# Re-laid front load, rescheduled first query projection, padded split-operand tiles, and reordered final transposes

A Trainium2 kernel in Tile, reviewed for correctness before it was run.

## The reference

~~~python
import jax, jax.numpy as jnp
from jax import lax
import numpy as np
D_MODEL = 1024
BATCH = 1
SEQ = 256
DEPTH = 1
N_META = 16
N_HEADS = 8
HEAD_DIM = 128
ATTN_WIDTH = N_HEADS * HEAD_DIM
N_IDX_HEADS = 8
IDX_DIM = 64
TOPK_MAX = 256
CONV_WIDTH = D_MODEL
CONV_K = 3
D_FF = ((8 * D_MODEL // 3 + 255) // 256) * 256
Q_BLOCK = 128
EPS = 1e-6
IDX_SCALE = (N_IDX_HEADS ** -0.5) * (IDX_DIM ** -0.5)
_PROJ_SIZES = [ATTN_WIDTH, ATTN_WIDTH, ATTN_WIDTH,
               N_IDX_HEADS * IDX_DIM, IDX_DIM, N_IDX_HEADS,
               CONV_WIDTH, CONV_WIDTH, CONV_WIDTH,
               D_MODEL, D_MODEL]
PROJ_WIDTH = int(sum(_PROJ_SIZES))
PROJ_SPLITS = [int(s) for s in np.cumsum(_PROJ_SIZES)[:-1]]
kernel_name = "hybrid_dsa_shortconv_gated_block"
def rmsnorm(x, g):
    xf = x.astype(jnp.float32)
    y = xf * lax.rsqrt(jnp.mean(xf * xf, axis=-1, keepdims=True) + EPS)
    return (y * g.astype(jnp.float32)).astype(x.dtype)
def dsa_attention(q, k, v, q_idx, k_idx, w_idx):
    b, l = q.shape[0], q.shape[1]
    topk = min(TOPK_MAX, l // 4)
    n_blk = -(-l // Q_BLOCK)
    lp = n_blk * Q_BLOCK
    def pad(a):
        return jnp.pad(a, [(0, 0), (0, lp - l)] + [(0, 0)] * (a.ndim - 2))
    q, k, v, q_idx, k_idx, w_idx = (pad(a) for a in (q, k, v, q_idx, k_idx, w_idx))
    key_pos = jnp.arange(lp)
    def to_blocks(a):
        return jnp.moveaxis(a.reshape((b, n_blk, Q_BLOCK) + a.shape[2:]), 1, 0)
    def one_block(args):
        q_b, qi_b, w_b, start = args
        q_pos = start + jnp.arange(Q_BLOCK)
        visible = key_pos[None, :] <= q_pos[:, None]
        rel = jax.nn.relu(jnp.einsum('bthd,bsd->bths', qi_b, k_idx).astype(jnp.float32))
        score = jnp.einsum('bths,bth->bts', rel, w_b.astype(jnp.float32) * IDX_SCALE)
        score = jnp.where(visible[None], score, -jnp.inf)
        _, sel = lax.top_k(score, topk)
        k_sel = jax.vmap(lambda kb, ib: kb[ib])(k, sel)
        v_sel = jax.vmap(lambda vb, ib: vb[ib])(v, sel)
        valid = sel <= q_pos[None, :, None]
        logits = jnp.einsum('bthd,btkhd->bthk', q_b, k_sel).astype(jnp.float32) * (HEAD_DIM ** -0.5)
        logits = jnp.where(valid[:, :, None, :], logits, -jnp.inf)
        p = jax.nn.softmax(logits, axis=-1).astype(v_sel.dtype)
        return jnp.einsum('bthk,btkhd->bthd', p, v_sel)
    starts = jnp.arange(n_blk) * Q_BLOCK
    out = lax.map(one_block, (to_blocks(q), to_blocks(q_idx), to_blocks(w_idx), starts))
    out = jnp.moveaxis(out, 0, 1).reshape(b, lp, N_HEADS, HEAD_DIM)
    return out[:, :l]
def short_conv(u, w):
    return lax.conv_general_dilated(
        u, w[:, None, :].astype(u.dtype), window_strides=(1,), padding=[(CONV_K - 1, 0)],
        dimension_numbers=('NWC', 'WIO', 'NWC'), feature_group_count=u.shape[-1])
def setup_inputs(seed: int = 0) -> dict:
    key = jax.random.key(seed)
    ks = jax.random.split(key, 16)
    f32 = jnp.float32
    nrm = lambda k, shape, scale: (jax.random.normal(k, shape, f32) * scale)
    gain = lambda k: 1.0 + 0.02 * jax.random.normal(k, (DEPTH, D_MODEL), f32)
    return {
        "x": nrm(ks[0], (BATCH, SEQ, D_MODEL), 1.0),
        "meta_tokens": nrm(ks[1], (N_META, D_MODEL), 1.0),
        "norm_mix_g": gain(ks[2]),
        "w_in": nrm(ks[3], (DEPTH, D_MODEL, PROJ_WIDTH), D_MODEL ** -0.5),
        "w_attn_out": nrm(ks[4], (DEPTH, ATTN_WIDTH, D_MODEL), ATTN_WIDTH ** -0.5),
        "conv_w": nrm(ks[5], (DEPTH, CONV_K, CONV_WIDTH), CONV_K ** -0.5),
        "w_conv_out": nrm(ks[6], (DEPTH, CONV_WIDTH, D_MODEL), CONV_WIDTH ** -0.5),
        "w_out": nrm(ks[7], (DEPTH, D_MODEL, D_MODEL), D_MODEL ** -0.5),
        "norm_ffn_g": gain(ks[8]),
        "w_gate": nrm(ks[9], (DEPTH, D_MODEL, D_FF), D_MODEL ** -0.5),
        "w_up": nrm(ks[10], (DEPTH, D_MODEL, D_FF), D_MODEL ** -0.5),
        "w_down": nrm(ks[11], (DEPTH, D_FF, D_MODEL), D_FF ** -0.5),
        "norm_final_g": 1.0 + 0.02 * jax.random.normal(ks[12], (D_MODEL,), f32),
    }
def reference(x, meta_tokens, norm_mix_g, w_in, w_attn_out, conv_w, w_conv_out, w_out,
              norm_ffn_g, w_gate, w_up, w_down, norm_final_g):
    b = x.shape[0]
    meta = jnp.broadcast_to(meta_tokens[None].astype(x.dtype), (b, N_META, x.shape[-1]))
    h = jnp.concatenate([meta, x], axis=1)
    l = h.shape[1]
    for i in range(DEPTH):
        a = rmsnorm(h, norm_mix_g[i])
        proj = a @ w_in[i]
        q, k, v, qi, ki, wi, cu, cb, cc, ga, gb = jnp.split(proj, PROJ_SPLITS, axis=-1)
        y_attn = dsa_attention(q.reshape(b, l, N_HEADS, HEAD_DIM),
                               k.reshape(b, l, N_HEADS, HEAD_DIM),
                               v.reshape(b, l, N_HEADS, HEAD_DIM),
                               qi.reshape(b, l, N_IDX_HEADS, IDX_DIM), ki, wi)
        y_attn = y_attn.reshape(b, l, ATTN_WIDTH) @ w_attn_out[i]
        y_conv = (cb * short_conv(cc * cu, conv_w[i])) @ w_conv_out[i]
        mixed = jax.nn.sigmoid(ga) * y_attn + jax.nn.sigmoid(gb) * y_conv
        h = h + mixed @ w_out[i]
        f = rmsnorm(h, norm_ffn_g[i])
        h = h + (jax.nn.silu(f @ w_gate[i]) * (f @ w_up[i])) @ w_down[i]
    out = rmsnorm(h, norm_final_g)
    return out[:, N_META:]
_drawn_inputs = setup_inputs
def setup_inputs(seed=0):
    import zlib
    import numpy as np
    out = dict(_drawn_inputs(seed))
    spreads = {}
    factors = {'norm_ffn_g': 4.514, 'norm_final_g': 2.888}
    for name, (base, spread) in spreads.items():
        noise = np.random.default_rng([zlib.crc32(name.encode()), seed]).standard_normal(out[name].shape)
        drawn = base * np.exp(spread * noise) if base else spread * noise
        out[name] = __import__('jax').numpy.asarray(drawn.astype(out[name].dtype))
    for name, factor in factors.items():
        out[name] = (out[name] * factor).astype(out[name].dtype)
    return out
~~~

## The kernel before

This version passed the check below.

~~~python
from contextlib import ExitStack
import numpy as np
import concourse.bacc as bacc
import concourse.bass as bass
import concourse.tile as tile
from concourse import mybir
from concourse.bass_utils import run_bass_kernel_spmd
from concourse.masks import make_identity
F32 = mybir.dt.float32
R = mybir.dt.float32r
AF = mybir.ActivationFunctionType
OP = mybir.AluOpType
P = 128
D = 1024
KT = D // P
S = 256
META = 16
L = S + META
H = 8
HD = 128
NI = 8
DI = 64
TOPK = min(256, L // 4)
FF = 2816
NF = FF // P
EPS = 1e-6
IDX_SCALE = (NI ** -0.5) * (DI ** -0.5)
SCALE = HD ** -0.5
NEG = -3e38
BIAS = -1e30
SEEN = (P + META, L)
OFF = (0, P + META)
RAW = 7
HIS = 7
LOS = 6
AHEAD = 4
WARM = 4
QI = 4
WQ = QI * P
WIDE = WQ + L + 8
FIRST = [(1, 2), (2, 3), (3, 4), (4, 6), (6, 8)]
def unit_order():
    units = [("qi", j) for j in range(QI)] + [("ki", 0)]
    for j in range(KT):
        units += [("cc", j), ("cu", j), ("cb", j)]
    for h in range(H):
        units += [("k", h), ("q", h), ("v", h)]
    units += [("ga", 0), ("gb", 0), ("co", 0), ("ga", 1), ("gb", 1), ("co", 1), ("ao", 0), ("ao", 1)]
    for j in range(2, KT):
        units += [("ga", j), ("gb", j), ("co", j), ("ao", j)]
    units += [("wo", j) for j in range(KT)]
    for j in range(NF):
        units += [("gate", j), ("up", j)]
    units += [("down", j) for j in range(NF)]
    return units
UNITS = unit_order()
def program(nc, tc, front, by_token, weights, out):
    ctx = ExitStack()
    pool = lambda name, bufs: ctx.enter_context(tc.tile_pool(name=name, bufs=bufs))
    one = pool("one", 1)
    two = pool("two", 2)
    three = pool("three", 3)
    ring = pool("ring", 12)
    raws = pool("raws", RAW - QI)
    his = pool("his", HIS)
    los = pool("los", LOS)
    acc = ctx.enter_context(tc.tile_pool(name="acc", bufs=4, space=bass.MemoryType.PSUM))
    misc = ctx.enter_context(tc.tile_pool(name="misc", bufs=4, space=bass.MemoryType.PSUM))
    ctx.enter_context(tc.manual_schedule())
    act = nc.scalar.activation
    mm = nc.tensor.matmul
    V = nc.vector
    G = nc.gpsimd
    def bank():
        return acc.tile([P, 512], F32, name="acc")
    def side():
        return misc.tile([P, 512], F32, name="misc")
    def temp(n=L):
        t = ring.tile([P, L], F32, name="temp")
        return t[:, 0:n]
    class Pair:
        def __init__(self, where, shape, name):
            self.hi = where.tile(shape, R, name=name + "_hi")
            self.lo = where.tile(shape, R, name=name + "_lo")
    class Twin:
        def __init__(self, where, n, name):
            self.both = where.tile([P, KT, 2, n], R, name=name)
            self.hi, self.lo = self.both[:, :, 0], self.both[:, :, 1]
        def pair(self, k, c0):
            return self.both[:, k, :, c0:c0 + S]
        def high(self, k, c0):
            return self.hi[:, k, c0:c0 + S]
    class Apart:
        def __init__(self, where, name):
            self.both = where.tile([P, 2, KT, S], R, name=name)
            self.hi, self.lo = self.both[:, 0], self.both[:, 1]
        def pair(self, k, c0):
            return self.both[:, :, k]
        def high(self, k, c0):
            return self.hi[:, k]
    class Quarters:
        def __init__(self, where, name):
            self.both = where.tile([P, KT, 4, P + META // 2], R, name=name)
            self.hi, self.lo = self.both[:, :, 0:2, 0:P], self.both[:, :, 2:4, 0:P]
        def pair(self, k, c0):
            return self.both[:, k, :, 0:P]
        def high(self, k, c0):
            return self.hi[:, k]
    in_two = lambda w: w.rearrange("p (e c) -> p e c", e=2)
    raw = {}
    high = {}
    got = {}
    state = {"dma": 0, "hi": 0, "lo": 0}
    pending = []
    def flush():
        while pending:
            pending.pop(0)()
    def split(hi, lo, src, now=False):
        act(hi, src, AF.Copy)
        low = lambda: V.tensor_sub(lo, src, hi.bitcast(F32))
        if now:
            low()
        else:
            pending.append(low)
    def load_to(n):
        while state["dma"] < min(n, len(UNITS)):
            i = state["dma"]
            slot = i % RAW
            if slot < QI:
                raw[i] = strips[:, 2 * slot:2 * slot + 2]
            else:
                raw[i] = raws.tile([P, 2, WQ], F32, name="raw")
            nc.sync.dma_start(raw[i], weights[i - QI].rearrange("p (e c) -> p e c", e=2))
            state["dma"] += 1
    def high_to(n):
        while state["hi"] < min(n, len(UNITS)):
            i = state["hi"]
            high[i] = his.tile([P, D], R, name="whi")
            act(in_two(high[i]), raw[i], AF.Copy)
            state["hi"] += 1
    def split_to(n):
        high_to(n)
        while state["lo"] < min(n, len(UNITS)):
            i = state["lo"]
            lo = los.tile([P, D], R, name="wlo")
            V.tensor_sub(in_two(lo), raw.pop(i), in_two(high[i].bitcast(F32)))
            got[i] = (high.pop(i), lo)
            state["lo"] += 1
            load_to(i + 1 + RAW)
    def ahead(i):
        n = min(AHEAD, i - QI)
        split_to(i + 1 + n)
        high_to(i + 2 + n)
        flush()
    ones = one.tile([P, 1], F32, name="ones")
    V.memset(ones, 1.0)
    act(temp(1), ones, AF.Copy)
    stacks = [(one.tile([64 + META, P], R, name=f"vm{b}"), one.tile([64 + META, S], R, name=f"pm{b}")) for b in range(2)]
    half = one.tile([P, 3], F32, name="half")
    V.memset(half, -0.5)
    first_in = one.tile([P, KT, WIDE], F32, name="front")
    half_q = WQ // 2
    for c in (slice(half_q, WIDE), slice(0, half_q)):
        nc.sync.dma_start(first_in[:, 0, c], front[:, 0, c])
    for a, b in FIRST:
        nc.sync.dma_start(first_in[:, a:b], front[:, a:b])
    strips = first_in[:, :, 0:WQ]
    h_all = first_in[:, :, WQ:WQ + L]
    hT = h_all[:, :, META:L]
    g_mix, g_ffn, g_fin, cw = ([first_in[:, k, WQ + L + i:WQ + L + i + n] for k in range(KT)]
                               for i, n in ((0, 1), (1, 1), (2, 1), (3, 3)))
    zeros = temp(S)
    G.memset(zeros, 0.0)
    for pair in stacks:
        for t in pair:
            act(t, zeros[0:64 + META, 0:t.shape[1]], AF.Copy)
    state["dma"] = QI
    load_to(QI + 2)
    x_all = one.tile([P, 3, D], F32, name="big0")
    nc.sync.dma_start(x_all[0:META, 2], by_token[0:META])
    for t in range(2):
        nc.sync.dma_start(x_all[:, t], by_token[META + t * P:META + t * P + P])
    load_to(RAW)
    mean = one.tile([P, 3], F32, name="mean")
    steep = one.tile([P, 2, 2], F32, name="steep")
    V.memset(mean, 1.0)
    ident = one.tile([P, P], F32, name="ident")
    make_identity(nc, ident)
    def warm(n):
        o = bank()
        for _ in range(n):
            mm(o[:, 0:S], nc.const_aps.tensor(1.0, [P, P], F32), nc.const_aps.tensor(1.0, [P, S], F32), start=True, stop=True)
    ALL = [(0, META), (META, P), (META + P, P)]
    B = [(0, P), (P, P)]
    def token_sums(parts, groups, where=bank):
        o = [where() for _ in groups]
        for t, (c0, n) in enumerate(groups):
            for i, sq in enumerate(parts):
                mm(o[t][0:n, 0:1], sq[:, c0:c0 + n], ones, start=i == 0, stop=i == len(parts) - 1)
        return o
    def inverse_rms(o, r):
        V.tensor_scalar(r, o[:, 0:1], 1.0 / D, EPS, op0=OP.mult, op1=OP.add)
        G.tensor_tensor(r, r, half[:, 0:1], OP.pow)
    def spread(r, groups, where=side):
        o = where()
        for i, (c0, n) in enumerate(groups):
            nc.tensor.transpose(o[:, c0:c0 + n], r[0:n, i:i + 1].to_broadcast([n, P]), ident[0:n, 0:n])
        return o
    uT = Twin(one, L, "aT")
    rstd = one.tile([P, L], F32, name="rstd")
    rstd2 = one.tile([P, L], F32, name="rstd2")
    def three_passes(o, wh, wl, xh, xl, first, last):
        mm(o, wh, xh, start=first, stop=False)
        mm(o, wh, xl, start=False, stop=False)
        mm(o, wl, xh, start=False, stop=last)
    def narrow(i, src, c0=0, midway=None):
        n = src.hi.shape[2]
        o = bank()[:, 0:n - c0]
        hi, lo = got.pop(i)
        w = lambda k: slice(k * P, k * P + P)
        for k in range(KT):
            if midway and k == KT // 2:
                midway()
            xh, xl = src.hi[:, k, c0:n], src.lo[:, k, c0:n]
            three_passes(o, hi[:, w(k)], lo[:, w(k)], xh, xl, k == 0, k == KT - 1)
        return o
    def halves(o):
        return o.rearrange("p (h c) -> p h c", h=2)
    def accumulate(h, o):
        V.tensor_tensor(h, h, o[:, 0:S], OP.add)
        if o.shape[1] > S:
            V.tensor_tensor(h, h, o[:, S:2 * S], OP.add)
    def total(o):
        t = temp(S)
        act(t, o[:, S:2 * S], AF.Copy)
        V.tensor_tensor(t, o[:, 0:S], t, OP.add)
        return t
    def into(o, x):
        return o.rearrange("p (h c) -> p h c", h=x.shape[1]) if len(x.shape) == 3 else o
    def wide_high(o, w, src, k, c0, **kw):
        x = src.pair(k, c0)
        mm(into(o, x), w, x, **kw)
    def wide_low(o, w, src, k, c0, **kw):
        x = src.high(k, c0)
        mm(into(o[:, 0:S], x), w, x, **kw)
    def product(i, src, c0=0, midway=None):
        o = bank()
        hi, lo = got.pop(i)
        w = lambda k: slice(k * P, k * P + P)
        for k in range(KT - 1):
            if midway and k == KT // 2:
                midway()
            wide_high(o, hi[:, w(k)], src, k, c0, start=k == 0, stop=False)
            wide_low(o, lo[:, w(k)], src, k, c0, start=False, stop=False)
        k = KT - 1
        wide_low(o, lo[:, w(k)], src, k, c0, start=False, stop=False)
        wide_high(o, hi[:, w(k)], src, k, c0, start=False, stop=True)
        return o
    bias = one.tile([P, OFF[1] + L], F32, name="bias")
    qi = one.tile([P, NI, S], R, name="big2")
    scratch = one.tile([P, 2, OFF[1] + L], F32, name="scratch")
    sc, work = scratch[:, 0], scratch[:, 1]
    wsc = one.tile([P, 2, NI], F32, name="wsc")
    ki = Pair(one, [P, L], "ki")
    def indexer_keys(o):
        k = temp(L)[0:DI]
        V.tensor_tensor(k, o[0:DI], rstd[0:DI], OP.mult)
        act(ki.hi[0:DI], k, AF.Copy)
        act(ki.hi[DI:P], k, AF.Copy)
        V.tensor_sub(ki.lo[0:DI], k, ki.hi[0:DI].bitcast(F32))
        act(ki.lo[DI:P], ki.lo[0:DI].bitcast(F32), AF.Copy)
        wT = temp(S)
        rows = slice(DI, DI + NI)
        V.scalar_tensor_tensor(wT[rows], o[rows, META:L], IDX_SCALE, rstd2[rows, META:L], op0=OP.mult, op1=OP.mult)
        return wT[rows]
    def indexer_weights(wT):
        rows = slice(DI, DI + NI)
        o = side()
        for t in range(2):
            nc.tensor.transpose(o[:, t * NI:t * NI + NI], wT[:, t * P:t * P + P], ident[rows, rows])
        V.tensor_copy(wsc.rearrange("p t n -> p (t n)"), o[:, 0:2 * NI])
    def indexer_queries(o, j):
        rows = [(slice(e * DI, e * DI + DI), slice(DI - e * DI, P - e * DI)) for e in range(2)]
        for e, (mine, other) in enumerate(rows):
            act(qi[mine, 2 * j + e], o[mine, 0:S], AF.Copy)
        for e, (mine, other) in enumerate(rows):
            V.tensor_sub(qi[other, 2 * j + e], o[mine, 0:S], qi[mine, 2 * j + e].bitcast(F32))
    def scores(t, head):
        n = SEEN[t]
        o = side()
        c = slice(t * P, t * P + P)
        mm(o[:, 0:n], qi[:, head, c], ki.hi[:, 0:n], start=True, stop=False)
        mm(o[:, 0:n], qi[:, head, c], ki.lo[:, 0:n], start=False, stop=True)
        r = temp(n)
        act(r, o[:, 0:n], AF.Relu)
        s = sc[:, OFF[t]:OFF[t] + n]
        w = wsc[:, t, head:head + 1]
        if head == 0:
            V.tensor_scalar(s, r, w, None, op0=OP.mult)
        else:
            V.scalar_tensor_tensor(s, r, w, s, op0=OP.mult, op1=OP.add)
    def causal(t):
        s = sc[:, OFF[t] + SEEN[t] - P:OFF[t] + SEEN[t]]
        G.affine_select(s, s, [[-1, P]], OP.is_ge, NEG, base=0, channel_multiplier=1)
    def topk_steps(t):
        cols = slice(OFF[t], OFF[t] + SEEN[t])
        s, w, b = sc[:, cols], work[:, cols], bias[:, cols]
        rounds = -(-TOPK // 8)
        cur = s
        for i in range(rounds):
            m8 = ring.tile([P, 8], F32, name="m8")
            V.max(m8, cur)
            left = TOPK - i * 8
            if left < 8:
                V.memset(m8[:, left:8], NEG)
            V.match_replace(w, m8, cur, NEG)
            cur = w
            yield
        V.tensor_tensor(b, w, s, OP.is_equal)
        act(b, b, AF.Copy, scale=BIAS)
        yield
    keep = {}
    def later(tag):
        if tag not in keep:
            keep[tag] = Apart(one, tag)
        return keep[tag]
    yT = lambda: later("big0")
    attn = lambda: later("big1")
    mix = lambda: later("big2")
    steps = []
    tasks = [(t, head) for t in range(2) for head in range(NI)]
    def conv_gate(o):
        t = temp(S + 2)
        act(t, o, AF.Copy)
        G.tensor_tensor(t, t, rstd2[:, META - 2:L], OP.mult)
        keep["cc"] = t
    def conv_in(j, cu):
        u = temp(S + 2)
        V.tensor_tensor(u, cu, keep.pop("cc"), OP.mult)
        taps = [temp(S) for _ in range(3)]
        for i, t in enumerate(taps):
            act(t, u[:, i:S + i], AF.Copy, scale=cw[j][:, i:i + 1])
        c = taps[0]
        G.tensor_tensor(c, c, taps[1], OP.add)
        G.tensor_tensor(c, c, taps[2], OP.add)
        G.tensor_tensor(c, c, rstd[:, META:L], OP.mult)
        keep["conv"] = c
    def conv_out(j, cb):
        c = keep.pop("conv")
        def gated():
            V.tensor_tensor(c, c, cb, OP.mult)
            split(yT().hi[:, j], yT().lo[:, j], c)
        keep["gated"] = gated
    def logits():
        k, q = keep["k"], keep["q"]
        o = side()
        for t in range(2):
            c = slice(t * P, t * P + P)
            three_passes(o[:, OFF[t]:OFF[t] + SEEN[t]], q.hi[:, c], q.lo[:, c], k.hi[:, 0:SEEN[t]], k.lo[:, 0:SEEN[t]],
                         True, True)
        p = three.tile([P, OFF[1] + L], F32, name="p")
        mx = ring.tile([P, 2], F32, name="mx")
        sm = ring.tile([P, 2], F32, name="sm")
        for t in range(2):
            cols = slice(OFF[t], OFF[t] + SEEN[t])
            V.tensor_tensor_reduce(p[:, cols], o[:, cols], bias[:, cols], 1.0, NEG, OP.add, OP.max, mx[:, t:t + 1])
        V.tensor_tensor(mx, mx, steep[:, 0], OP.mult)
        for t in range(2):
            cols = slice(OFF[t], OFF[t] + SEEN[t])
            act(p[:, cols], p[:, cols], AF.Exp, bias=mx[:, t:t + 1], scale=steep[:, 1, t:t + 1], accum_out=sm[:, t:t + 1])
        keep["p"], keep["sm"] = p, sm
    def normalise():
        p, sm = keep["p"], keep["sm"]
        V.reciprocal(sm, sm)
        for t in range(2):
            cols = slice(OFF[t], OFF[t] + SEEN[t])
            V.tensor_scalar(p[:, cols], p[:, cols], sm[:, t:t + 1], None, op0=OP.mult)
    def values(h):
        vT = keep.pop("vT")
        o = side()
        nc.tensor.transpose(o[:, 0:P], vT[:, META:META + P], ident)
        nc.tensor.transpose(o[:, P:2 * P], vT[:, META + P:L], ident)
        nc.tensor.transpose(o[0:META, 2 * P:3 * P], vT[:, 0:META], ident)
        v = Pair(two, [P, 2 * P], "v")
        vm = stacks[h % 2][0]
        om = o[0:META, 2 * P:3 * P]
        scaled = [(v.hi[:, t * P:t * P + P], v.lo[:, t * P:t * P + P], o[:, t * P:t * P + P], mean[:, t + 1:t + 2])
                  for t in range(2)]
        meta = mean[0:META, 0:1]
        scaled.append((vm[0:META], vm[64:64 + META], om, meta))
        for hi, _, src, r in scaled:
            act(hi, src, AF.Copy, scale=r)
        act(vm[32:32 + META], om, AF.Copy, scale=meta)
        def low():
            for hi, lo, src, r in scaled:
                V.scalar_tensor_tensor(lo, src, r, hi.bitcast(F32), op0=OP.mult, op1=OP.subtract)
        pending.append(low)
        keep["v"] = v
    def turned(h):
        p = keep.pop("p")
        o = side()
        for i, c in enumerate((META, OFF[1] + META, OFF[1] + META + P)):
            nc.tensor.transpose(o[:, i * P:i * P + P], p[:, c:c + P], ident)
        om = side()
        for t in range(2):
            nc.tensor.transpose(om[0:META, t * P:t * P + P], p[:, OFF[t]:OFF[t] + META], ident)
        pt = two.tile([P, 2, 3 * P], R, name="pt")
        pm = stacks[h % 2][1]
        split(pt[:, 0], pt[:, 1], o[:, 0:3 * P])
        om = om[0:META, 0:S]
        act(pm[0:META], om, AF.Copy)
        act(pm[64:64 + META], om, AF.Copy)
        pending.append(lambda: V.tensor_sub(pm[32:32 + META], om, pm[0:META].bitcast(F32)))
        keep["pt"] = pt
    def attend(h):
        v, pt = keep.pop("v"), keep.pop("pt")
        vm, pm = stacks[h % 2]
        o = side()
        mm(halves(o), v.hi[:, 0:P], pt[:, :, 0:S], start=True, stop=False)
        mm(o[:, 0:S], v.lo[:, 0:P], pt[:, 0, 0:S], start=False, stop=False)
        mm(o[:, 0:S], vm, pm, start=False, stop=False)
        mm(o[:, P:S], v.lo[:, P:S], pt[:, 0, S:S + P], start=False, stop=False)
        mm(halves(o)[:, :, P:S], v.hi[:, P:S], pt[:, :, S:S + P], start=False, stop=True)
        split(attn().hi[:, h], attn().lo[:, h], total(o))
    def step(i):
        kind, j = UNITS[i]
        final = i == first["wo"] - 1
        if (kind, j) in (("gb", 1), ("ao", 0)):
            flush()
        if not final:
            ahead(i)
        if kind == "cc":
            o = narrow(i, uT, META - 2)
            some_scores()
            conv_gate(o)
        elif kind == "cu":
            o = narrow(i, uT, META - 2)
            if j == 0:
                indexer_weights(keep.pop("wi"))
            some_scores()
            if j:
                keep.pop("gated")()
            else:
                indexer_queries(queries[3], 3)
            conv_in(j, o)
        elif kind == "cb":
            o = narrow(i, uT, META)
            some_scores()
            conv_out(j, o)
        elif kind == "k":
            o = narrow(i, uT)
            behind(j, 0)
            t = temp()
            V.tensor_tensor(t, o, rstd, OP.mult)
            k = Pair(two, [P, L], "k")
            split(k.hi, k.lo, t)
            if j == 0:
                keep.pop("gated")()
            keep["k"] = k
        elif kind == "q":
            if j:
                normalise()
            o = total(product(i, uT, META)) if j else narrow(i, uT, META)
            q = Pair(two, [P, S], "q")
            split(q.hi, q.lo, o, now=j == 0)
            keep["q"] = q
        elif kind == "v":
            o = narrow(i, uT)
            behind(j, 2)
            vT = temp(L)
            act(vT, o, AF.Copy)
            keep["vT"] = vT
        elif kind in ("ga", "gb"):
            if (kind, j) == ("gb", 0):
                normalise()
            o = product(i, uT, META) if j > 1 else narrow(i, uT, META)
            if (kind, j) == ("ga", 0):
                behind(H, 0)
            if (kind, j) == ("ga", 1):
                behind(H, 2)
            t = total(o) if j > 1 else temp(S)
            V.tensor_tensor(t, t if j > 1 else o, rstd[:, META:L], OP.mult)
            act(t, t, AF.Sigmoid)
            keep[kind, j] = t
        elif kind == "co":
            o = product(i, yT(), midway=(lambda: attend(H - 1)) if j == 1 else None)
            t = keep["gb", j]
            V.tensor_tensor(t, t, total(o), OP.mult)
        elif kind == "ao":
            o = total(product(i, attn())) if j < KT - 1 else narrow(i, attn())
            t = keep.pop(("ga", j))
            V.tensor_tensor(t, t, o, OP.mult)
            V.tensor_tensor(t, t, keep.pop(("gb", j)), OP.add)
            split(mix().hi[:, j], mix().lo[:, j], t, now=final)
        if final:
            ahead(i)
        if steps:
            next(steps.pop(0))
    def behind(j, stage):
        if stage == 0 and j > 1:
            attend(j - 2)
        if stage == 0 and 0 < j <= H:
            logits()
        if stage == 2 and j > 0:
            values(j - 1)
            turned(j - 1)
    def some_scores():
        for _ in range(2):
            if tasks:
                t, head = tasks.pop(0)
                scores(t, head)
                if head == NI - 1:
                    causal(t)
                    steps.extend([topk_steps(t)] * (-(-TOPK // 8) + 1))
    first = {}
    for i, (kind, j) in enumerate(UNITS):
        first.setdefault(kind, i)
    warm(WARM)
    queries = [side() for _ in range(QI)]
    for k in range(KT):
        i, c = k // 2, slice((k % 2) * 512, (k % 2) * 512 + 512)
        if k % 2 == 0:
            high[i], low = his.tile([P, D], R, name="whi"), los.tile([P, D], R, name="wlo")
        if k:
            act(uT.hi[:, k], h_all[:, k], AF.Copy, scale=g_mix[k])
            act(high[i][:, c], strips[:, k], AF.Copy)
        else:
            V.tensor_scalar(uT.hi[:, k], h_all[:, k], g_mix[k], None, op0=OP.mult)
            for part in (slice(half_q, WQ), slice(0, half_q)):
                act(high[i][:, part], strips[:, k, part], AF.Copy)
        V.scalar_tensor_tensor(uT.lo[:, k], h_all[:, k], g_mix[k], uT.hi[:, k].bitcast(F32),
                               op0=OP.mult, op1=OP.subtract)
        V.tensor_sub(low[:, c], strips[:, k], high[i][:, c].bitcast(F32))
        w = [slice(c.start + j * P, c.start + j * P + P) for j in range(QI)]
        for j in range(QI) if k else (2, 3, 0, 1):
            mm(queries[j][:, 0:S], high[i][:, w[j]], uT.hi[:, k, META:L], start=k == 0, stop=False)
        for j in range(QI):
            mm(queries[j][:, 0:S], high[i][:, w[j]], uT.lo[:, k, META:L], start=False, stop=False)
        for j in range(QI):
            mm(queries[j][:, 0:S], low[:, w[j]], uT.hi[:, k, META:L], start=False, stop=k == KT - 1)
        if k % 2:
            high.pop(i)
            state["hi"] = state["lo"] = i + 1
            load_to(i + 1 + RAW)
    def mean_square(col, n, t):
        act(x_all[0:n, t], x_all[0:n, t], AF.Square, scale=D ** -0.5, accum_out=mean[0:n, col:col + 1])
    def all_rms():
        o = spread(mean, ALL, bank)
        act(rstd, o[:, 0:L], AF.Copy)
        act(rstd2, o[:, 0:L], AF.Square)
    split_to(QI + 2)
    mean_square(0, META, 2)
    mean_square(1, P, 0)
    x = x_all[:, 1]
    V.tensor_tensor_reduce(x, x, x, 1.0 / D, 0.0, OP.mult, OP.add, mean[:, 2:3])
    V.tensor_scalar(mean, mean, EPS, None, op0=OP.add)
    G.tensor_tensor(mean, mean, half, OP.pow)
    indexer_queries(queries[0], 0)
    indexer_queries(queries[1], 1)
    split_to(QI + 3)
    indexer_queries(queries[2], 2)
    keys = narrow(QI, uT)
    high_to(QI + 4)
    gate = narrow(QI + 1, uT, META - 2, midway=all_rms)
    for sign in range(2):
        V.tensor_scalar(steep[:, sign], mean[:, 1:3], (2 * sign - 1) * SCALE, None, op0=OP.mult)
    keep["wi"] = indexer_keys(keys)
    conv_gate(gate)
    for i in range(QI + 2, first["wo"]):
        step(i)
    by_half = lambda h: h.rearrange("p (t c) -> p t c", t=2)
    fT = Quarters(one, "aT")
    sq_sum = one.tile([P, S], F32, name="sq_sum")
    def squares(j, h):
        if j == 0:
            act(sq_sum, h, AF.Square)
        else:
            sq = temp(S)
            act(sq, h, AF.Square)
            if j == KT - 1:
                return sq
            G.tensor_tensor(sq_sum, sq_sum, sq, OP.add)
    for j in range(KT):
        i = first["wo"] + j
        ahead(i)
        o = product(i, mix()) if j < KT - 1 else narrow(i, mix())
        h = hT[:, j]
        accumulate(h, o)
        act(fT.hi[:, j], by_half(h), AF.Copy, scale=g_ffn[j])
        pending.append(lambda j=j, h=h: V.scalar_tensor_tensor(
            fT.lo[:, j], by_half(h), g_ffn[j], fT.hi[:, j].bitcast(F32), op0=OP.mult, op1=OP.subtract))
        if j == KT - 1:
            flush()
        sq_last = squares(j, h)
    gu = [Apart(one, f"big{b}") for b in range(3)]
    rstd = rstd[:, 0:S]
    for j in range(NF):
        i = first["gate"] + 2 * j
        ahead(i)
        og = product(i, fT)
        if j == 0:
            o = token_sums([sq_sum, sq_last], B)
            r = ring.tile([P, 2], F32, name="rt")
            for t in range(2):
                V.tensor_scalar(r[:, t:t + 1], o[t][:, 0:1], 1.0 / D, EPS, op0=OP.mult, op1=OP.add)
            G.tensor_tensor(r, r, half[:, 0:2], OP.pow)
            ahead(i + 1)
            ou = product(i + 1, fT)
            act(rstd, spread(r, B)[:, 0:S], AF.Copy)
        s = total(og)
        V.tensor_tensor(s, s, rstd, OP.mult)
        act(s, s, AF.Silu)
        G.tensor_tensor(s, s, rstd, OP.mult)
        if j:
            ahead(i + 1)
            ou = product(i + 1, fT)
        V.tensor_tensor(s, s, total(ou), OP.mult)
        split(gu[j // KT].hi[:, j % KT], gu[j // KT].lo[:, j % KT], s)
    for j in range(KT):
        o = bank()
        for k in range(NF):
            b = j * NF + k
            i = first["down"] + b // KT
            if b % KT == 0:
                ahead(i)
            hi, lo = got[i]
            w = slice((b % KT) * P, (b % KT) * P + P)
            x = gu[k // KT]
            if j == KT - 1:
                three_passes(o[:, 0:S], hi[:, w], lo[:, w], x.hi[:, k % KT], x.lo[:, k % KT], k == 0, k == NF - 1)
            elif k < NF - 1:
                wide_high(o, hi[:, w], x, k % KT, 0, start=k == 0, stop=False)
                wide_low(o, lo[:, w], x, k % KT, 0, start=False, stop=False)
            else:
                wide_low(o, lo[:, w], x, k % KT, 0, start=False, stop=False)
                wide_high(o, hi[:, w], x, k % KT, 0, start=False, stop=True)
            if b % KT == KT - 1:
                got.pop(i)
        h = hT[:, j]
        if j < KT - 1:
            accumulate(h, o)
            squares(j, h)
        else:
            sq_last = temp(S)
            for c0, n in B:
                c = slice(c0, c0 + n)
                V.tensor_tensor(h[:, c], h[:, c], o[:, c], OP.add)
                act(sq_last[:, c], h[:, c], AF.Square)
        act(h, h, AF.Copy, scale=g_fin[j])
    tps = [[side() for _ in range(2)] for _ in range(2)]
    def turn_out(t, k):
        n = k // 2
        c = (n // 2) * S + (k % 2) * P
        nc.tensor.transpose(tps[t][n % 2][:, c:c + P], hT[:, k, t * P:t * P + P], ident)
    for t in range(2):
        for k in range(3):
            turn_out(t, k)
    o = token_sums([sq_sum, sq_last], B)
    for t in range(2):
        for k in range(3, KT):
            turn_out(t, k)
    r = ring.tile([P, 2], F32, name="rt")
    for t in range(2):
        inverse_rms(o[t], r[:, t:t + 1])
    y_out = one.tile([P, 2, D], F32, name="big0")
    y = [y_out[:, t] for t in range(2)]
    for t in range(2):
        for n in range(2):
            of = slice(n * S, n * S + S)
            act(y[t][:, 2 * n * S:2 * n * S + S], tps[t][0][:, of], AF.Copy, scale=r[:, t:t + 1])
            V.tensor_scalar(y[t][:, 2 * n * S + S:2 * n * S + 2 * S], tps[t][1][:, of], r[:, t:t + 1], None, op0=OP.mult)
            nc.sync.dma_start(out[t * P:t * P + P, n * 512:n * 512 + 512], y[t][:, n * 512:n * 512 + 512])
    ctx.close()
def by_columns(w):
    n = w.shape[1]
    return w.reshape(-1, P, n // P, P).transpose(2, 0, 1, 3).reshape(-1, KT, P, P).transpose(0, 2, 1, 3).reshape(-1, P, D)
def columns(v):
    return v.reshape(-1, KT, P).transpose(2, 0, 1).reshape(P, -1)
def kernel(x, meta_tokens, norm_mix_g, w_in, w_attn_out, conv_w, w_conv_out, w_out,
           norm_ffn_g, w_gate, w_up, w_down, norm_final_g):
    f = lambda a: np.asarray(a)
    w_in = f(w_in)[0]
    sizes = [("q", 1024), ("k", 1024), ("v", 1024), ("qi", 512), ("ki", 64), ("wi", 8),
             ("cu", 1024), ("cb", 1024), ("cc", 1024), ("ga", 1024), ("gb", 1024)]
    parts, c = {}, 0
    for name, n in sizes:
        parts[name] = w_in[:, c:c + n]
        c += n
    blocks = {n: by_columns(parts[n]) for n in ("q", "k", "v", "cu", "cb", "cc", "ga", "gb")}
    blocks["ki"] = by_columns(np.concatenate([parts["ki"], parts["wi"], parts["ki"][:, 0:P - DI - NI]], axis=1))
    blocks["ao"] = by_columns(f(w_attn_out)[0])
    blocks["co"] = by_columns(f(w_conv_out)[0])
    blocks["wo"] = by_columns(f(w_out)[0])
    blocks["gate"] = by_columns(f(w_gate)[0])
    blocks["up"] = by_columns(f(w_up)[0])
    blocks["down"] = by_columns(f(w_down)[0])
    h = np.concatenate([f(meta_tokens), f(x)[0]])
    taps = f(conv_w)[0].reshape(3, KT, P).transpose(2, 1, 0).reshape(P, KT, 3)
    gains = [columns(g)[:, :, None] for g in (f(norm_mix_g)[0], f(norm_ffn_g)[0], f(norm_final_g))]
    arrays = {
        "front": np.concatenate([parts["qi"].reshape(KT, P, WQ).transpose(1, 0, 2), h.reshape(L, KT, P).transpose(2, 1, 0),
                                 *gains, taps, np.zeros((P, KT, 2), np.float32)], axis=2),
        "by_token": h,
        "weights": np.stack([blocks[kind][j] for kind, j in UNITS[QI:]]),
    }
    nc = bacc.Bacc("TRN2", target_bir_lowering=False, num_devices=1)
    feeds, args = {}, {}
    for name, a in arrays.items():
        a = np.ascontiguousarray(a)
        feeds[f"in_{name}_dram"] = a
        args[name] = nc.dram_tensor(f"in_{name}_dram", a.shape, mybir.dt.from_np(a.dtype), kind="ExternalInput").ap()
    out = nc.dram_tensor("out_0_dram", (S, D), F32, kind="ExternalOutput").ap()
    with tile.TileContext(nc) as tc:
        program(nc, tc, out=out, **args)
    r = run_bass_kernel_spmd(nc, [feeds], core_ids=[0])
    return r.results[0]["out_0_dram"].reshape(1, S, D)
~~~

## The change

The front tensor now carries each contraction block's tokens, gains and taps before its indexer query weights. It is flattened per partition, so a short first DMA brings everything the first matmuls need. The first block's splits and matmuls run in two halves of the weight columns, and block 1's rounded activations are made early on the Vector engine. Split activation tiles keep the high and low parts of one block side by side with padded rows, and `sq_sum` takes over the finished `scratch` slot to pay for the padding. At the end, the first six of the first token tile's transposes go ahead of the token sums to fill the wait for the last column.

~~~diff
--- before.py
+++ after.py
@@ -37,9 +37,11 @@
 WARM = 4
 QI = 4
 WQ = QI * P
 WIDE = WQ + L + 8
-FIRST = [(1, 2), (2, 3), (3, 4), (4, 6), (6, 8)]
+HEAD = WIDE - WQ
+CUT = WIDE - WQ // 2
+FIRST = [(0, CUT), (CUT, 2 * WIDE)] + [(a * WIDE, b * WIDE) for a, b in ((2, 3), (3, 4), (4, 6), (6, 8))]
 def unit_order():
     units = [("qi", j) for j in range(QI)] + [("ki", 0)]
     for j in range(KT):
         units += [("cc", j), ("cu", j), ("cb", j)]
@@ -89,14 +91,14 @@
         def pair(self, k, c0):
             return self.both[:, k, :, c0:c0 + S]
         def high(self, k, c0):
             return self.hi[:, k, c0:c0 + S]
-    class Apart:
+    class Padded:
         def __init__(self, where, name):
-            self.both = where.tile([P, 2, KT, S], R, name=name)
-            self.hi, self.lo = self.both[:, 0], self.both[:, 1]
+            self.both = where.tile([P, KT, 2, L], R, name=name)
+            self.hi, self.lo = self.both[:, :, 0, 0:S], self.both[:, :, 1, 0:S]
         def pair(self, k, c0):
-            return self.both[:, :, k]
+            return self.both[:, k, :, 0:S]
         def high(self, k, c0):
             return self.hi[:, k]
     class Quarters:
         def __init__(self, where, name):
@@ -158,17 +160,15 @@
     stacks = [(one.tile([64 + META, P], R, name=f"vm{b}"), one.tile([64 + META, S], R, name=f"pm{b}")) for b in range(2)]
     half = one.tile([P, 3], F32, name="half")
     V.memset(half, -0.5)
     first_in = one.tile([P, KT, WIDE], F32, name="front")
-    half_q = WQ // 2
-    for c in (slice(half_q, WIDE), slice(0, half_q)):
-        nc.sync.dma_start(first_in[:, 0, c], front[:, 0, c])
+    flat = first_in.rearrange("p k c -> p (k c)")
     for a, b in FIRST:
-        nc.sync.dma_start(first_in[:, a:b], front[:, a:b])
-    strips = first_in[:, :, 0:WQ]
-    h_all = first_in[:, :, WQ:WQ + L]
+        nc.sync.dma_start(flat[:, a:b], front[:, a:b])
+    strips = first_in[:, :, HEAD:WIDE]
+    h_all = first_in[:, :, 0:L]
     hT = h_all[:, :, META:L]
-    g_mix, g_ffn, g_fin, cw = ([first_in[:, k, WQ + L + i:WQ + L + i + n] for k in range(KT)]
+    g_mix, g_ffn, g_fin, cw = ([first_in[:, k, L + i:L + i + n] for k in range(KT)]
                                for i, n in ((0, 1), (1, 1), (2, 1), (3, 3)))
     zeros = temp(S)
     G.memset(zeros, 0.0)
     for pair in stacks:
@@ -321,9 +321,9 @@
         yield
     keep = {}
     def later(tag):
         if tag not in keep:
-            keep[tag] = Apart(one, tag)
+            keep[tag] = Padded(one, tag)
         return keep[tag]
     yT = lambda: later("big0")
     attn = lambda: later("big1")
     mix = lambda: later("big2")
@@ -516,29 +516,43 @@
     for i, (kind, j) in enumerate(UNITS):
         first.setdefault(kind, i)
     warm(WARM)
     queries = [side() for _ in range(QI)]
+    part = WQ // 2
+    cuts = [slice(0, part), slice(part, WQ)]
+    pairs = [range(0, QI // 2), range(QI // 2, QI)]
     for k in range(KT):
-        i, c = k // 2, slice((k % 2) * 512, (k % 2) * 512 + 512)
+        i, c0 = k // 2, (k % 2) * WQ
         if k % 2 == 0:
             high[i], low = his.tile([P, D], R, name="whi"), los.tile([P, D], R, name="wlo")
-        if k:
-            act(uT.hi[:, k], h_all[:, k], AF.Copy, scale=g_mix[k])
-            act(high[i][:, c], strips[:, k], AF.Copy)
+        hi, lo = high[i][:, c0:c0 + WQ], low[:, c0:c0 + WQ]
+        w = [slice(j * P, j * P + P) for j in range(QI)]
+        u_high = lambda k: V.tensor_scalar(uT.hi[:, k], h_all[:, k], g_mix[k], None, op0=OP.mult)
+        u_low = lambda: V.scalar_tensor_tensor(uT.lo[:, k], h_all[:, k], g_mix[k], uT.hi[:, k].bitcast(F32),
+                                               op0=OP.mult, op1=OP.subtract)
+        w_high = lambda c: act(hi[:, c], strips[:, k, c], AF.Copy)
+        w_low = lambda c: V.tensor_sub(lo[:, c], strips[:, k, c], hi[:, c].bitcast(F32))
+        if k == 0:
+            u_high(0)
+            w_high(cuts[0])
+            u_low()
+            w_low(cuts[0])
+            w_high(cuts[1])
+            u_high(1)
+            w_low(cuts[1])
         else:
-            V.tensor_scalar(uT.hi[:, k], h_all[:, k], g_mix[k], None, op0=OP.mult)
-            for part in (slice(half_q, WQ), slice(0, half_q)):
-                act(high[i][:, part], strips[:, k, part], AF.Copy)
-        V.scalar_tensor_tensor(uT.lo[:, k], h_all[:, k], g_mix[k], uT.hi[:, k].bitcast(F32),
-                               op0=OP.mult, op1=OP.subtract)
-        V.tensor_sub(low[:, c], strips[:, k], high[i][:, c].bitcast(F32))
-        w = [slice(c.start + j * P, c.start + j * P + P) for j in range(QI)]
-        for j in range(QI) if k else (2, 3, 0, 1):
-            mm(queries[j][:, 0:S], high[i][:, w[j]], uT.hi[:, k, META:L], start=k == 0, stop=False)
-        for j in range(QI):
-            mm(queries[j][:, 0:S], high[i][:, w[j]], uT.lo[:, k, META:L], start=False, stop=False)
-        for j in range(QI):
-            mm(queries[j][:, 0:S], low[:, w[j]], uT.hi[:, k, META:L], start=False, stop=k == KT - 1)
+            if k > 1:
+                act(uT.hi[:, k], h_all[:, k], AF.Copy, scale=g_mix[k])
+            w_high(slice(0, WQ))
+            u_low()
+            w_low(slice(0, WQ))
+        for group in pairs if k == 0 else [range(QI)]:
+            for j in group:
+                mm(queries[j][:, 0:S], hi[:, w[j]], uT.hi[:, k, META:L], start=k == 0, stop=False)
+            for j in group:
+                mm(queries[j][:, 0:S], hi[:, w[j]], uT.lo[:, k, META:L], start=False, stop=False)
+            for j in group:
+                mm(queries[j][:, 0:S], lo[:, w[j]], uT.hi[:, k, META:L], start=False, stop=k == KT - 1)
         if k % 2:
             high.pop(i)
             state["hi"] = state["lo"] = i + 1
             load_to(i + 1 + RAW)
@@ -569,9 +583,9 @@
     for i in range(QI + 2, first["wo"]):
         step(i)
     by_half = lambda h: h.rearrange("p (t c) -> p t c", t=2)
     fT = Quarters(one, "aT")
-    sq_sum = one.tile([P, S], F32, name="sq_sum")
+    sq_sum = one.tile([P, S], F32, name="scratch")
     def squares(j, h):
         if j == 0:
             act(sq_sum, h, AF.Square)
         else:
@@ -591,9 +605,9 @@
             fT.lo[:, j], by_half(h), g_ffn[j], fT.hi[:, j].bitcast(F32), op0=OP.mult, op1=OP.subtract))
         if j == KT - 1:
             flush()
         sq_last = squares(j, h)
-    gu = [Apart(one, f"big{b}") for b in range(3)]
+    gu = [Padded(one, f"big{b}") for b in range(3)]
     rstd = rstd[:, 0:S]
     for j in range(NF):
         i = first["gate"] + 2 * j
         ahead(i)
@@ -651,15 +665,13 @@
     def turn_out(t, k):
         n = k // 2
         c = (n // 2) * S + (k % 2) * P
         nc.tensor.transpose(tps[t][n % 2][:, c:c + P], hT[:, k, t * P:t * P + P], ident)
-    for t in range(2):
-        for k in range(3):
-            turn_out(t, k)
+    for k in range(6):
+        turn_out(0, k)
     o = token_sums([sq_sum, sq_last], B)
-    for t in range(2):
-        for k in range(3, KT):
-            turn_out(t, k)
+    for t, k in [(0, 6), (0, 7)] + [(1, k) for k in range(KT)]:
+        turn_out(t, k)
     r = ring.tile([P, 2], F32, name="rt")
     for t in range(2):
         inverse_rms(o[t], r[:, t:t + 1])
     y_out = one.tile([P, 2, D], F32, name="big0")
@@ -697,10 +709,10 @@
     h = np.concatenate([f(meta_tokens), f(x)[0]])
     taps = f(conv_w)[0].reshape(3, KT, P).transpose(2, 1, 0).reshape(P, KT, 3)
     gains = [columns(g)[:, :, None] for g in (f(norm_mix_g)[0], f(norm_ffn_g)[0], f(norm_final_g))]
     arrays = {
-        "front": np.concatenate([parts["qi"].reshape(KT, P, WQ).transpose(1, 0, 2), h.reshape(L, KT, P).transpose(2, 1, 0),
-                                 *gains, taps, np.zeros((P, KT, 2), np.float32)], axis=2),
+        "front": np.concatenate([h.reshape(L, KT, P).transpose(2, 1, 0), *gains, taps, np.zeros((P, KT, 2), np.float32),
+                                 parts["qi"].reshape(KT, P, WQ).transpose(1, 0, 2)], axis=2).reshape(P, KT * WIDE),
         "by_token": h,
         "weights": np.stack([blocks[kind][j] for kind, j in UNITS[QI:]]),
     }
     nc = bacc.Bacc("TRN2", target_bir_lowering=False, num_devices=1)
~~~

## The check

The check is the build for the chip, then a run in the instruction-level simulator with its race detector on. The run must end, and the outputs must be finite and agree with the reference within bounds. The ways it can end:

A. it passes
B. a data race: two accesses to the same memory (SBUF, PSUM or DRAM) that nothing orders, a PSUM bank conflict among them
C. a semaphore race: a wait that different increments can meet, or an increment or clear that is not ordered with a wait and can change what the wait sees
D. deadlock or hang: instructions wait on each other for ever, whether the build finds the cycle, the simulator stops, or the run times out
E. NaN or inf turns up in an output or on the way
F. wrong values: finite, but they differ from the reference by more than the check allows
G. a read of memory that was never written or still holds another tile's data, or an access out of bounds
H. the build refuses the kernel: no space, an operand or instruction that the hardware rules do not allow, or a check of the builder such as low-precision accumulation
I. the chip stops the program with an error

## The review, before the run

**SBUF space.** This is the tightest place. `Padded` takes 8·2·272·4 = 17408 bytes per partition where `Apart` took 16384, three times over. Moving `sq_sum` into `scratch` returns 1024, so the net growth is 2048.

With 32-byte rounding the pools come to:
- `one`: 108096
- `two`: 18688
- `three`: 4992
- `ring`: 14592
- `raws`: 12288
- `his`: 28672
- `los`: 24576

The sum is 211904. The Trainium skill's SBUF page gives 224 KiB less a 16 KiB descriptor scratch, which is 212992. That leaves 1088 bytes for constants, which should be a few small columns. With a separate `sq_sum` only 64 bytes would remain, which explains the merge.

**`sq_sum` in the `scratch` slot.** `sc` and `work` are touched only by `scores`, `causal` and `topk_steps`. TOPK is 68, so there are 9 rounds and 10 yields per token tile, and `steps` receives exactly 10 entries per tile. The last score task is issued in the `cb` step of block 2. The remaining entries drain one per step, well before `wo`. The first write of `sq_sum` is the whole-tile `act(sq_sum, h, AF.Square)`. All old accessors precede it, so there is no cycle and no stale read.

**Front layout.** L + 3 + 3 + 2 = 280 = `HEAD`, and 280 + 512 = 792 = `WIDE`. The host concatenation has the same order. Gains sit at 272, 273 and 274 and taps at 275–277, matching `L + i`. `FIRST` covers 0–536, 536–1584, then whole blocks up to 6336 with no gap. `CUT` = 536 ends exactly at `strips[:, 0, 0:256]`. Writing through a rearranged view and reading through the tile is an existing pattern (`wsc`, `in_two(high[i])`).

**Reuse of `strips`.** The first refill is `load_to(i + 1 + RAW)` at k = 1. It loads unit 7 into slot 0, columns 280–792 of blocks 0 and 1. Every `w_high` and `w_low` of those blocks is issued earlier. `u_high(1)` reads only columns 0–272, so the refill does not touch its input.

**First loop.** The lambdas capture `k`, `hi` and `lo`, but all are called in the same trip; `u_high` takes its own `k`. At k = 0 both halves of `hi` and `lo` are written before the matmuls. At k = 1 `uT.hi[:, 1]` already exists, and `u_low()` reads it with k = 1. From k = 2 ACT writes it, so no block is skipped or written twice. Offsets `c0` = 0 or 512 with `w[j]` = 128j match the old slices.

**Query PSUM.** Four `side()` tiles occupy four banks. Each bank gets `start` only on its first k = 0 matmul, so grouping the columns in pairs cannot clear another group's bits. Per bank the order stays hi·hi, hi·lo, lo·hi. The `stop` falls on the last matmul at k = 7.

**Padded shapes.** `hi.shape[2]` is still 256, so `narrow` is right. `pair` is [P, 2, 256] with a step of 272, the same form `Twin` already feeds to the matmul. The 16 padding columns are never read. Tags `big0` to `big2` still pass from `x_all`/`qi` to `yT`/`attn`/`mix`, then `gu`, then `y_out`, in program order.

**Tail.** Every (t, k) occurs once: (0, 0–5), (0, 6–7), (1, 0–7). The four `tps` banks are first written in their old order. `token_sums` uses the separate `acc` pool. Transposes into one bank use disjoint columns and accumulate nothing. ACT reads `tps[t][0]` and the Vector engine reads `tps[t][1]`, so they use different banks.

**Numerics.** Only block 1's rounding moves from ACT to the Vector engine, as block 0 already did. The low part is computed from the actual high part, so the pair still represents the product and top-k selection should hold.

The least trusted place is the SBUF total, with about 1 KiB to spare.

A 0.91, B 0.015, C 0.005, D 0.01, E 0.005, F 0.015, G 0.01, H 0.025, I 0.005

Forecast: A.

## The result

The version passed the check. It also gave the right result on a Trainium2 chip.

## An earlier try

An earlier version of this change read memory that it had not written, or went out of bounds:

~~~text
RuntimeError: Attempt to read data for sbuf tensor whi_143 (id: 31) accessed memory that's uninitialized
~~~

From that version to this one:

~~~diff
--- before.py
+++ after.py
@@ -526,26 +526,22 @@
             high[i], low = his.tile([P, D], R, name="whi"), los.tile([P, D], R, name="wlo")
         hi, lo = high[i][:, c0:c0 + WQ], low[:, c0:c0 + WQ]
         w = [slice(j * P, j * P + P) for j in range(QI)]
-        u_high = lambda: V.tensor_scalar(uT.hi[:, k], h_all[:, k], g_mix[k], None, op0=OP.mult)
+        u_high = lambda k: V.tensor_scalar(uT.hi[:, k], h_all[:, k], g_mix[k], None, op0=OP.mult)
         u_low = lambda: V.scalar_tensor_tensor(uT.lo[:, k], h_all[:, k], g_mix[k], uT.hi[:, k].bitcast(F32),
                                                op0=OP.mult, op1=OP.subtract)
         w_high = lambda c: act(hi[:, c], strips[:, k, c], AF.Copy)
         w_low = lambda c: V.tensor_sub(lo[:, c], strips[:, k, c], hi[:, c].bitcast(F32))
         if k == 0:
-            u_high()
+            u_high(0)
             w_high(cuts[0])
             u_low()
             w_low(cuts[0])
             w_high(cuts[1])
-            late = [lambda: w_low(cuts[1])]
-        elif k == 1:
-            u_high()
-            late[0]()
-            w_high(slice(0, WQ))
-            u_low()
-            w_low(slice(0, WQ))
+            u_high(1)
+            w_low(cuts[1])
         else:
-            act(uT.hi[:, k], h_all[:, k], AF.Copy, scale=g_mix[k])
+            if k > 1:
+                act(uT.hi[:, k], h_all[:, k], AF.Copy, scale=g_mix[k])
             w_high(slice(0, WQ))
             u_low()
             w_low(slice(0, WQ))
~~~

## Why

The version passed the check and also gave the right result on a Trainium2 chip. The earlier try shows one place where the change could fail, the first projection loop.

**Closures in the first loop.** `w_low` and `w_high` look up `hi`, `lo` and `k` when they are called. The earlier try stored `late = [lambda: w_low(cuts[1])]` at k = 0 and called it at k = 1. By then `w_low`, `hi`, `lo` and `k` had all been rebound for k = 1, with `c0` = 512.

The deferred call therefore read `hi[:, 256:512]` of the k = 1 half, which is columns 768 to 1023 of the first `whi` tile. The line that writes them, `w_high(slice(0, WQ))`, came after it. This matches the message: a tensor named `whi_143` "accessed memory that's uninitialized". By the code, every other read of a `whi` tile comes after its write.

That try had a second fault. The k = 0 matmuls of the second pair read `lo[:, w[j]]` for j = 2 and 3, and those columns of block 0 were never written at all. Binding the closure correctly but still calling it at k = 1 would have left the write behind those matmuls in code order (not run).

The passing version cures both. It calls `w_low(cuts[1])` inside trip 0, ahead of the matmuls. Only `u_high(1)` reaches forward, and it takes `k` as an argument.

**The early `u_high(1)`.** The Vector queue holds it ahead of `w_low(cuts[1])`. Beyond its place in that queue it waits only for the second front load, columns 536 to 1583. `w_high(cuts[1])` needs that load too, so no cycle arises. The guard `if k > 1` keeps ACT from writing the same block again.

**Front layout.** 272 + 3 + 3 + 2 = 280 = `HEAD`, and the host concatenates in that order. `CUT` = 536 ends after the first 256 weight columns of block 0. A host order that disagreed with `strips` or `g_mix` would have given finite wrong values (not run).

**Refill of `strips`.** At k = 1, `load_to(i + 1 + RAW)` loads unit 7 into columns 280 to 791 of blocks 0 and 1. All splits of those blocks precede it in the code, and tokens and gains lie below column 280.

**PSUM.** The Trainium skill's page "PSUM — Partial Sum Buffer" says the first matmul of a group clears the written-bits of its whole bank over the quadrants it writes. Each query has its own bank, with `start=k == 0` on one matmul only. Regrouping by pairs cannot clear another query's bits.

**SBUF space and `sq_sum`.** The pools come to 211904 bytes per partition against about 212992. `sq_sum` shares the `scratch` slot. The 20 top-k entries drain one per step, starting at unit 9, and end at unit 28, while `wo` begins at unit 85. Its first write covers the whole tile. By the same count a separate `sq_sum` would leave 64 bytes for constants; whether that fits was not run.

**Tail.** All sixteen transposes are issued once, into disjoint columns of four banks. The token sums use the other PSUM pool.

The evidence does not isolate the padding, the `sq_sum` sharing or the new transpose order: no run shown leaves out just one of them. It also does not show how much time the change saves.

## On a chip

A simulator pass alone would leave open whether real PSUM bits and concurrent bank accesses behave as modelled; the skill's PSUM page says that cleared bits give wrong numbers with no error, and that colliding accesses raise an error, though some wrong reads come without it. Here the chip run gave the right result, which answers this for that run. Nothing shown covers other inputs, repeated runs or speed.

## The review in hindsight

The forecast was right. The step that counted was "The lambdas capture `k`, `hi` and `lo`, but all are called in the same trip; `u_high` takes its own `k`." That is exactly the property that the earlier try lacked. The following check, "At k = 0 both halves of `hi` and `lo` are written before the matmuls", closes the second fault of that try.

The review ranked SBUF space as the least trusted place. Its sum agrees with a recount, and the build accepted the kernel, but the shown failure, which belongs to the earlier try, came from the closures.

One detail can be misread. "`u_high(1)` reads only columns 0–272" is right with the last column counted: tokens in columns 0 to 271 and the gain in column 272. Some other ranges in the review leave the end out. The refill starts at column 280, so the conclusion stands.

## What to carry to other kernels

When a loop builds small closures over its loop variables, check the trip in which each one is called, not the trip in which it is made. A deferred call uses the rebound slices unless it bound them when it was made, and the earlier try read an unwritten part of a tile for that reason. When a write is moved later to fill a wait, also find every reader of that write in code order, since a correct binding alone does not put the write before its readers. A step that must run ahead for the next trip should take its index as an argument.
